# A change to a kernel

A Trainium2 kernel in Tile. Each change is traced through the code before it is run; then its result is given, and at the end why.

## The inputs

From the reference program:

~~~python
D_MODEL = 1024
BATCH = 1
SEQ = 1024
DEPTH = 1
FOX_HEAD_DIM = 64
FOX_HEADS = (D_MODEL // 2) // FOX_HEAD_DIM
FOX_WIDTH = FOX_HEADS * FOX_HEAD_DIM
RET_HEAD_DIM = 128
RET_HEADS = (D_MODEL - FOX_WIDTH) // RET_HEAD_DIM
RET_WIDTH = RET_HEADS * RET_HEAD_DIM
MIX_WIDTH = FOX_WIDTH + RET_WIDTH
D_FF = 256 * int(math.ceil(8 * D_MODEL / 3 / 256))
CONV_WIDTH = 3
Q_BLOCK = 128
RET_CHUNK = 128
ROPE_BASE = 10000.0
LN_EPS = 1e-5
GN_EPS = 1e-6
ALPHA = (2 * DEPTH) ** 0.25
BETA = (8 * DEPTH) ** -0.25
IN_SIZES = [FOX_WIDTH, FOX_WIDTH, FOX_WIDTH, FOX_HEADS,
            RET_WIDTH, RET_WIDTH, RET_WIDTH, RET_WIDTH]
IN_COLS = sum(IN_SIZES)
IN_SPLITS = [int(v) for v in np.cumsum(IN_SIZES)[:-1]]
kernel_name = "fox_retnet_hymba_deepnorm_adaln_layer"
_drawn_inputs = setup_inputs
def setup_inputs(seed: int = 0) -> dict:
    key = jax.random.key(seed)
    ks = jax.random.split(key, 16)
    f32 = jnp.float32
    x = jax.random.normal(ks[0], (BATCH, SEQ, D_MODEL), f32)
    c = jax.random.normal(ks[1], (BATCH, D_MODEL), f32)
    w_ada = jax.random.normal(ks[2], (DEPTH, D_MODEL, 6 * D_MODEL), f32) * D_MODEL ** -0.5
    b_ada = 0.01 * jax.random.normal(ks[3], (DEPTH, 6 * D_MODEL), f32)
    col_scale = np.ones((IN_COLS,), np.float32)
    fv0 = 2 * FOX_WIDTH
    col_scale[fv0:fv0 + FOX_WIDTH] = BETA
    rv0 = 3 * FOX_WIDTH + FOX_HEADS + 2 * RET_WIDTH
    col_scale[rv0:rv0 + RET_WIDTH] = BETA
    w_in = (jax.random.normal(ks[4], (DEPTH, D_MODEL, IN_COLS), f32)
            * D_MODEL ** -0.5 * jnp.asarray(col_scale))
    b_f = 2.0 + 0.1 * jax.random.normal(ks[5], (DEPTH, FOX_HEADS), f32)
    w_out = jax.random.normal(ks[6], (DEPTH, MIX_WIDTH, D_MODEL), f32) * MIX_WIDTH ** -0.5 * BETA
    ln1_g = 1.0 + 0.02 * jax.random.normal(ks[7], (DEPTH, D_MODEL), f32)
    ln1_b = 0.02 * jax.random.normal(ks[8], (DEPTH, D_MODEL), f32)
    w_up = jax.random.normal(ks[9], (DEPTH, D_MODEL, 2 * D_FF), f32) * D_MODEL ** -0.5 * BETA
    conv_w = jax.random.normal(ks[10], (DEPTH, CONV_WIDTH, 2 * D_FF), f32) * CONV_WIDTH ** -0.5
    conv_b = 0.02 * jax.random.normal(ks[11], (DEPTH, 2 * D_FF), f32)
    w_down = jax.random.normal(ks[12], (DEPTH, D_FF, D_MODEL), f32) * D_FF ** -0.5 * BETA
    ln2_g = 1.0 + 0.02 * jax.random.normal(ks[13], (DEPTH, D_MODEL), f32)
    ln2_b = 0.02 * jax.random.normal(ks[14], (DEPTH, D_MODEL), f32)
    return {"x": x, "c": c, "w_ada": w_ada, "b_ada": b_ada, "w_in": w_in,
            "b_f": b_f, "w_out": w_out, "ln1_g": ln1_g, "ln1_b": ln1_b,
            "w_up": w_up, "conv_w": conv_w, "conv_b": conv_b, "w_down": w_down,
            "ln2_g": ln2_g, "ln2_b": ln2_b}
def setup_inputs(seed=0):
    import zlib
    import numpy as np
    out = dict(_drawn_inputs(seed))
    spreads = {}
    factors = {'b_ada': 8.0,
     'b_f': 64.0,
     'ln1_g': 7.872,
     'ln1_b': 8.283,
     'conv_b': 8.0,
     'ln2_g': 7.517,
     'ln2_b': 7.871}
    for name, (base, spread) in spreads.items():
        noise = np.random.default_rng([zlib.crc32(name.encode()), seed]).standard_normal(out[name].shape)
        drawn = base * np.exp(spread * noise) if base else spread * noise
        out[name] = __import__('jax').numpy.asarray(drawn.astype(out[name].dtype))
    for name, factor in factors.items():
        out[name] = (out[name] * factor).astype(out[name].dtype)
    return out
~~~

## The kernel

This version passes the check below. Parts that the changes do not touch are left out, as marked.

~~~python
from contextlib import ExitStack
import concourse.bass as bass
import concourse.tile as tile
from concourse import mybir
from concourse.masks import make_identity
from concourse._compat import with_exitstack
F32 = mybir.dt.float32
F32R = mybir.dt.float32r
BF16 = mybir.dt.bfloat16
I32 = mybir.dt.int32
AF = mybir.ActivationFunctionType
ALU = mybir.AluOpType
P = 128
S = 1024
D = 1024
NT = S // P
ND = D // P
FH = 8
RH = 4
DFF = 2816
NFF = DFF // P
ALPHA = 2.0 ** 0.25
LN_EPS = 1e-5
GN_EPS = 1e-6
BIG = 1e30
# ... lines 26 to 50 left out
):
    nc = tc.nc
    PS = bass.MemoryType.PSUM
    cp = ctx.enter_context(tc.tile_pool(name="cp", bufs=1))
    sp = ctx.enter_context(tc.tile_pool(name="sp", bufs=1))
    dp = ctx.enter_context(tc.tile_pool(name="dp", bufs=1, space=bass.MemoryType.DRAM))
    NB = {"H": 16, "VM": 10, "R": 3, "X": 16, "S": 2, "T": 4}
    def slot(tag, shape, dtype, name):
        return sp.tile(shape, dtype, tag=tag, bufs=NB[tag], name=name)
    def tmp(shape, dtype, name):
        return sp.tile(shape, dtype, tag="T", bufs=4, name=name)
    def small(shape, name):
        return sp.tile(shape, F32, tag="s", bufs=24, name=name)
    def f(ap):
        return ap.bitcast(F32)
    ident = cp.tile([P, P], F32, tag="ident", name="ident")
    make_identity(nc, ident)
    identb = cp.tile([P, P], BF16, tag="identb", name="identb")
    nc.vector.tensor_copy(identb, ident)
    epsc = cp.tile([P, 1], F32, tag="epsc", name="epsc")
    nc.vector.memset(epsc, LN_EPS)
    ones = cp.tile([P, P], F32, tag="ones", name="ones")
    nc.vector.memset(ones, 1.0)
    maskb = cp.tile([P, P], BF16, tag="maskb", name="maskb")
# ... lines 75 to 79 left out
    tri = cp.tile([P, P], F32, tag="tri", name="tri")
# ... lines 81 to 85 left out
    cs = cp.tile([P, ND], F32, tag="cs", name="cs")
    nc.sync.dma_start(cs, cT)
    bcol = cp.tile([P, 4, ND], F32, tag="bcol", name="bcol")
    nc.sync.dma_start(bcol, b_cols)
    cse = small([P, ND], "cse")
    nc.scalar.activation(cse, cs, AF.Exp, scale=-1.0)
# ... lines 92 to 98 left out
    mod2 = cp.tile([P, 2, ND], F32, tag="mod2", name="mod2")
    g_row = cp.tile([P, D], F32, tag="g_row", name="g_row")
    def rsqrt(y, t, n, name):
        nc.vector.tensor_scalar(
            out=y.bitcast(I32), in0=t.bitcast(I32), scalar1=-0.5,
            scalar2=float(0x5F3759DF), op0=ALU.mult, op1=ALU.add,
        )
        w = small([P, n], f"w{name}")
        for _ in range(3):
            if n == 1:
                nc.vector.scalar_tensor_tensor(
                    out=w, in0=y, scalar=t, in1=y, op0=ALU.mult, op1=ALU.mult
                )
            else:
                nc.vector.tensor_tensor(out=w, in0=y, in1=y, op=ALU.mult)
                nc.vector.tensor_tensor(out=w, in0=w, in1=t, op=ALU.mult)
            nc.vector.tensor_scalar(
                out=w, in0=w, scalar1=-0.5, scalar2=1.5, op0=ALU.mult, op1=ALU.add
            )
            nc.vector.tensor_tensor(out=y, in0=y, in1=w, op=ALU.mult)
    ps = ctx.enter_context(tc.tile_pool(name="ps", bufs=1, space=PS))
    def bank2(name):
        return ps.tile([P, 1024], F32, tag="A", bufs=2, name=name)
    def bank(name):
        return ps.tile([P, 512], F32, tag="B", bufs=4, name=name)
    def bcast_rows(src, n):
        return bass.AP(tensor=src.tensor, offset=src.offset, ap=[[0, P], [1, n]])
    gates = dp.tile([2, D], F32, tag="gates", name="gates")
    def mod_part(m, k, st):
        if k == 0:
            st["acc"] = slot("VM", [P, D], F32, f"macc{m}")
        acc = st["acc"]
        a = st["a"]
        if k == 0:
            nc.vector.tensor_scalar(
                out=acc, in0=a, scalar1=cs[:, 0:1], scalar2=None, op0=ALU.mult
            )
        else:
            nc.vector.scalar_tensor_tensor(
                out=acc, in0=a, scalar=cs[:, k:k + 1], in1=acc,
                op0=ALU.mult, op1=ALU.add,
            )
    def mod_end(m, acc):
        if m < 2:
# ... lines 143 to 148 left out
            nc.vector.tensor_tensor(
                out=mod2[:, m, :], in0=pt[:, :ND], in1=bcol[:, 2 + m, :], op=ALU.add
            )
            return
        row = slot("R", [1, D], F32, f"grow{m}")
        nc.sync.dma_start(row, b_rows[m - 2:m - 1, :])
        for n in range(2):
            sl = slice(n * 512, (n + 1) * 512)
            pt = bank(f"mr{m}_{n}")
            nc.tensor.matmul(pt[0:1, :], ones[:, 0:1], acc[:, sl], start=True, stop=True)
            nc.vector.tensor_tensor(
                out=row[:, sl], in0=row[:, sl], in1=pt[0:1, :], op=ALU.add
            )
        nc.sync.dma_start(gates[m - 2:m - 1, :], row)
    hhi, hlo = [], []
    def ret_w(h, j, raw):
        tag = "X" if h % 2 == 0 else "VM"
        w = slot(tag, [P, 2, 512], F32R, f"wr{h}_{j}")
        nc.scalar.copy(w[:, 0, :], raw)
        eng = nc.vector if h == 1 else nc.gpsimd
        eng.tensor_tensor(out=w[:, 1, :], in0=raw, in1=f(w[:, 0, :]), op=ALU.subtract)
        return w
    def three(pt, ahi, alo, whi, wlo, start, stop):
        nc.tensor.matmul(pt, ahi, whi, start=start, stop=False)
        nc.tensor.matmul(pt, ahi, wlo, start=False, stop=False)
        nc.tensor.matmul(pt, alo, whi, start=False, stop=stop)
    blk = tc.block(name='r', schedule_with_timeline_sim=True)
    blk.__enter__()
    fa = [bank2(f"fa{i}") for i in range(2)]
    first = [fa[0][:, :512], fa[0][:, 512:], fa[1][:, :512], fa[1][:, 512:]]
    first += [bank(f"fb{i}") for i in range(3)]
    m1 = bank("m1")
    w0 = []
    mod1 = cp.tile([P, ND, 2], F32, tag="mod1", name="mod1")
    DIRECT = {0: 2, 1: 2}
    def h_slice(j):
        a = [slot("VM", [P, 4, 256], F32, f"ada1_{j}_{k}") for k in range(2)]
        for k in range(2):
            nc.sync.dma_start(a[k], ada1[j, :, 4 * k:4 * k + 4, :])
        xt = slot("X", [P, S], F32, f"xt{j}")
        nc.sync.dma_start(xt, xT[j * P:(j + 1) * P, :])
        raw = slot("R", [P, 512], F32, f"wrr0_{j}")
        nc.sync.dma_start(raw, w_ret[0, :, j, :])
        w0.append(ret_w(0, j, raw))
        acc = tmp([P, 256], F32, f"acc1_{j}")
        for k in range(ND - DIRECT.get(j, 0)):
            src = a[k // 4][:, k % 4, :]
            if k == 0:
                nc.vector.tensor_scalar(
                    out=acc, in0=src, scalar1=cs[:, 0:1], scalar2=None, op0=ALU.mult
                )
            else:
                nc.vector.scalar_tensor_tensor(
                    out=acc, in0=src, scalar=cs[:, k:k + 1], in1=acc,
                    op0=ALU.mult, op1=ALU.add,
                )
        return a, acc, xt
    def h_mod(j, a, acc, xt):
        pt = m1[:, 2 * j:2 * j + 2]
        for i in range(2):
# ... lines 209 to 223 left out
        sc, sh = mod1[:, j, 0:1], mod1[:, j, 1:2]
        nc.scalar.activation(hi, xt, AF.Identity, scale=sc, bias=sh)
        nc.scalar.activation(xt, xt, AF.Identity, scale=sc, bias=sh)
        nc.gpsimd.tensor_tensor(out=lo, in0=xt, in1=f(hi), op=ALU.subtract)
        hhi.append(hi)
        hlo.append(lo)
    hs = [h_slice(0), h_slice(1), h_slice(2)]
    h_mod(0, *hs[0])
    h_mod(1, *hs[1])
    for j in range(ND):
        if j + 3 < ND:
            hs.append(h_slice(j + 3))
        hi, lo = hhi[j], hlo[j]
        for c in range(7):
            if c == 3 and j + 2 < ND:
                h_mod(j + 2, *hs[j + 2])
            t = hi[:, c * P:(c + 1) * P]
            nc.tensor.matmul(first[c], t, w0[j][:, 0, :], start=(j == 0), stop=False)
            nc.tensor.matmul(first[c], t, w0[j][:, 1, :], start=False, stop=False)
        for c in range(7):
            nc.tensor.matmul(first[c], lo[:, c * P:(c + 1) * P], w0[j][:, 0, :],
                             start=False, stop=(j == ND - 1))
    tr = slot("S", [P, 2, NT, 64], F32, "trig")
    nc.sync.dma_start(tr, trig)
    dec = slot("S", [P, RH, P], F32, "dec")
    nc.sync.dma_start(dec, decay)
    rc = cp.tile([P, 3, RH], F32, tag="rc", name="rc")
    nc.sync.dma_start(rc, rcols)
    mixR = dp.tile([RH, P, S], F32, tag="mixR", name="mixR")
    def ret_load(h, j, ws):
        raw = slot("R", [P, 2, 512], F32, f"wrr{h}_{j}")
        nc.sync.dma_start(raw, w_ret[h, :, j:j + 2, :])
        ws.append(ret_w(h, j, raw[:, 0, :]))
        ws.append(ret_w(h, j + 1, raw[:, 1, :]))
    def ret_proj(h, c, ws, part, pt):
        if part == 0:
            pt = bank2(f"rp{h}_{c}")[:, :512]
        for j in range(4 * part, 4 * part + 4):
            three(pt, hhi[j][:, c * P:(c + 1) * P], hlo[j][:, c * P:(c + 1) * P],
                  ws[j][:, 0, :], ws[j][:, 1, :], j == 0, j == ND - 1)
        return pt
    def ret_evac(h, c, pt, st):
        row = st["st"][c // 2][:, c % 2, :]
        nc.scalar.copy(row, pt)
        qk = row[:, 0:256].rearrange("p (a b d) -> p a b d", a=2, b=2)
        cos = tr[:, 0, c, :]
        sb = tr[:, 1, c, :].unsqueeze(1).to_broadcast([P, 2, 64])
        t2 = tmp([P, 2, 2, 64], F32, f"rt{h}_{c}")
        nc.gpsimd.tensor_tensor(out=t2[:, :, 0, :], in0=qk[:, :, 1, :], in1=sb, op=ALU.mult)
        nc.gpsimd.tensor_tensor(out=t2[:, :, 1, :], in0=qk[:, :, 0, :], in1=sb, op=ALU.mult)
        nc.vector.tensor_tensor(
            out=qk, in0=qk, in1=cos.unsqueeze(1).unsqueeze(1).to_broadcast([P, 2, 2, 64]),
            op=ALU.mult,
        )
        nc.vector.tensor_tensor(
            out=qk[:, :, 0, :], in0=qk[:, :, 0, :], in1=t2[:, :, 0, :], op=ALU.subtract
        )
        nc.vector.tensor_tensor(
            out=qk[:, :, 1, :], in0=qk[:, :, 1, :], in1=t2[:, :, 1, :], op=ALU.add
        )
    def ret_a(h, c, st):
        row = st["st"][c // 2][:, c % 2, :]
        pq = bank(f"pq{h}_{c}")
        nc.tensor.transpose(pq[:, 0:128], row[:, 0:P], ident)
        nc.tensor.transpose(pq[:, 128:256], row[:, P:2 * P], ident)
        qkT = tmp([P, 256], F32, f"qkT{h}_{c}")
        nc.scalar.copy(qkT, pq[:, 0:256])
        st["qkT", c] = qkT
        if c < NT - 1:
            kz = sp.tile([P, P], F32, tag="kz", bufs=1, name=f"kz{h}_{c}")
            nc.vector.tensor_scalar(
                out=kz, in0=row[:, P:2 * P], scalar1=rc[:, 0, h:h + 1], scalar2=None,
                op0=ALU.mult,
            )
            st["kz"] = kz
    def ret_b(h, c, st):
        row = st["st"][c // 2][:, c % 2, :]
        qkT, v = st["qkT", c], row[:, 2 * P:3 * P]
        pS = bank(f"pS{h}_{c}")
        nc.tensor.matmul(pS[:, 0:128], qkT[:, 128:256], qkT[:, 0:128], start=True, stop=True)
        if c < NT - 1:
            nc.tensor.matmul(pS[:, 128:256], st["kz"], v, start=True, stop=True)
        sT = sp.tile([P, P], F32, tag="sT", bufs=1, name=f"sT{h}_{c}")
        nc.vector.tensor_tensor(out=sT, in0=pS[:, 0:128], in1=dec[:, h, :], op=ALU.mult)
        st["sT"] = sT
        if c < NT - 1:
            R = sp.tile([P, P], F32, tag="Rs", bufs=2, name=f"R{h}_{c}")
            if c == 0:
                nc.vector.tensor_copy(R, pS[:, 128:256])
            else:
                nc.vector.scalar_tensor_tensor(
                    out=R, in0=st["R"][-1], scalar=rc[:, 1, h:h + 1], in1=pS[:, 128:256],
                    op0=ALU.mult, op1=ALU.add,
                )
            st["R"].append(R)
    def ret_c(h, c, st):
        row = st["st"][c // 2][:, c % 2, :]
        q, k, v, g = (row[:, i * P:(i + 1) * P] for i in range(4))
        po = bank(f"po{h}_{c}")
        nc.tensor.matmul(po[:, 0:128], st["sT"], v, start=True, stop=(c == 0))
        if c > 0:
            nc.tensor.matmul(
                po[:, 0:128], st["qkT", c][:, 0:128], st["R"][c - 1], start=False, stop=True
            )
        bs = small([P, 6], f"bs{h}_{c}")
        nc.vector.bn_stats(out=bs, in_=po[:, 0:128])
        nc.scalar.copy(q, po[:, 0:128])
        nc.vector.bn_aggr(out=st["mv"][:, c, :], in_=bs)
        nc.scalar.activation(k, g, AF.Exp, scale=-1.0)
        nc.vector.tensor_scalar(out=k, in0=k, scalar1=1.0, scalar2=None, op0=ALU.add)
        nc.vector.reciprocal(k, k)
        nc.vector.tensor_tensor(out=g, in0=g, in1=k, op=ALU.mult)
    def ret_norm(h, st):
        t = small([P, NT], f"gt{h}")
        nc.vector.tensor_scalar(
            out=t, in0=st["mv"][:, :, 1], scalar1=rc[:, 2, h:h + 1], scalar2=None,
            op0=ALU.mult,
        )
        nc.vector.tensor_scalar(
            out=t, in0=t, scalar1=rc[:, 2, h:h + 1], scalar2=GN_EPS,
            op0=ALU.mult, op1=ALU.add,
        )
        r = small([P, NT], f"gr{h}")
        rsqrt(r, t, NT, f"g{h}")
        nc.vector.tensor_scalar(
            out=r, in0=r, scalar1=rc[:, 2, h:h + 1], scalar2=None, op0=ALU.mult
        )
        st["r"] = r
    def ret_gate(h, c, st):
        row = st["st"][c // 2][:, c % 2, :]
        o, g = row[:, 0:P], row[:, 3 * P:4 * P]
        nc.vector.tensor_scalar(
            out=o, in0=o, scalar1=st["mv"][:, c, 0:1], scalar2=st["r"][:, c:c + 1],
            op0=ALU.subtract, op1=ALU.mult,
        )
        nc.gpsimd.tensor_tensor(out=o, in0=o, in1=g, op=ALU.mult)
    def ret_out(h, half, st):
        pt = bank(f"py{h}_{half}")
        for i in range(4):
            c = half * 4 + i
            nc.tensor.transpose(
                pt[:, i * P:(i + 1) * P], st["st"][c // 2][:, c % 2, 0:P], ident
            )
        for q in range(2):
            yt = tmp([P, 256], F32, f"yt{h}_{half}_{q}")
            nc.scalar.copy(yt, pt[:, q * 256:(q + 1) * 256])
            s0 = half * 512 + q * 256
            nc.sync.dma_start(mixR[h, :, s0:s0 + 256], yt)
    wv = []
    def v_load(j):
        raw = slot("R", [P, 2, 520], F32, f"wvr{j}")
        nc.sync.dma_start(raw, w_v[:, j:j + 2, :])
        for i in range(2):
            w = slot("X", [P, 2, 520], F32R, f"wv{j + i}")
            nc.scalar.copy(w[:, 0, :], raw[:, i, :])
            nc.gpsimd.tensor_tensor(
                out=w[:, 1, :], in0=raw[:, i, :], in1=f(w[:, 0, :]), op=ALU.subtract
            )
            wv.append(w)
    sts = []
    def ret_state(h):
        sts.append({
            "st": [slot("X", [P, 2, 512], F32, f"rst{h}_{i}") for i in range(4)],
            "mv": sp.tile([P, NT, 2], F32, tag="mv", bufs=2, name=f"mv{h}"),
            "R": [],
        })
    mst = {}
    items = []
    OUT = {4: 0, 6: 1}
    for n in range(RH * NT):
        items.append((n, ret_a, n))
        if n > 0:
            items.append((n, ret_c, n - 1))
            c = n % NT
            if n >= NT:
                if c == 0:
                    items.append((n, ret_norm, n - 1))
                pair = range(2 * c - 2, 2 * c) if 1 <= c <= 4 else ()
                items += [(n, ret_gate, n - c - NT + k) for k in pair]
                if c in OUT:
                    items.append((n, ret_out, n - c - NT + OUT[c]))
        items.append((n, ret_b, n))
    last = RH * NT - 1
    head3 = last + 1 - NT
    items += [(last, ret_c, last), (last + 2, ret_norm, last)]
    items += [(last + 3 + k // 2, ret_gate, head3 + k) for k in range(NT)]
    items += [(last + 8, ret_out, head3), (last + 10, ret_out, head3 + 1)]
    def emit(m, count):
        if items and m - items[0][0] >= 2:
            count += 2
        while count > 0 and items and items[0][0] <= m:
            _, fn, n = items.pop(0)
            h, c = divmod(n, NT)
            if fn is ret_norm:
                fn(h, sts[h])
            elif fn in (ret_gate, ret_out):
                fn(h, c, sts[h])
            else:
                fn(h, c, sts[h])
                count -= 1
    def mod_load(n):
        m, k = divmod(n, ND)
        if m < 4:
            mst["next"] = slot("R", [P, D], F32, f"ada2_{m}_{k}")
            nc.sync.dma_start(mst["next"], ada2[m, k])
    def mod_piece(n):
        m, k = divmod(n, ND)
        if m < 4:
            mst["a"] = mst["next"]
            mod_load(n + 1)
            mod_part(m, k, mst)
            if k == ND - 1:
                mod_end(m, mst["acc"])
    ret_state(0)
    for c in range(7):
        ret_evac(0, c, first[c], sts[0])
    ws, nws = w0, []
    for j in range(0, ND, 2):
        ret_load(1, j, nws)
    mod_load(0)
    for m in range(NT - 1, RH * NT):
        h, c = divmod(m, NT)
        if c == 0:
            ret_state(h)
            ws, nws = nws, []
        pt = ret_proj(h, c, ws, 0, None)
        emit(m - 1, 2)
        ret_proj(h, c, ws, 1, pt)
        ret_evac(h, c, pt, sts[h])
        emit(m - 1, 1)
        if m >= NT:
            mod_piece(m - NT)
        if h > 0 and 3 <= c < 7:
            if h < RH - 1:
                ret_load(h + 1, 2 * (c - 3), nws)
            else:
                v_load(2 * (c - 3))
    blk.__exit__(None, None, None)
    def fox_w(h):
        raw = slot("R", [P, ND, P], F32, f"wqkr{h}")
        nc.sync.dma_start(raw, w_qk[h])
        whi = slot("X", [P, ND, P], F32R, f"wqh{h}")
        wlo = slot("X", [P, ND, P], F32R, f"wql{h}")
        nc.scalar.copy(whi, raw)
        for q in range(2):
            sl = slice(4 * q, 4 * q + 4)
            nc.vector.tensor_tensor(
                out=wlo[:, sl, :], in0=raw[:, sl, :], in1=f(whi[:, sl, :]), op=ALU.subtract
            )
        return whi, wlo
    bfb = cp.tile([P, FH], F32, tag="bfb", name="bfb")
    nc.sync.dma_start(bfb, bcast_rows(b_f, FH))
    L = cp.tile([P, NT, FH], F32, tag="L", name="L")
    V2 = [slot("VM", [P, NT, P], F32R, f"V2_{h}") for h in range(FH)]
    cum_d = dp.tile([64, P], F32, tag="cum_d", name="cum_d")
    def v_proj(c, n):
        n0, n1 = (0, 256) if n == 0 else (256, 520)
        pt = bank2(f"vp{c}_{n}") if c % 2 else bank(f"vp{c}_{n}")
        for j in range(ND):
            three(pt[:, :n1 - n0], hhi[j][:, c * P:(c + 1) * P],
                  hlo[j][:, c * P:(c + 1) * P],
                  wv[j][:, 0, n0:n1], wv[j][:, 1, n0:n1], j == 0, j == ND - 1)
        if n == 1:
            nc.vector.tensor_tensor(
                out=L[:, c, :], in0=pt[:, 256:264], in1=bfb, op=ALU.add
            )
        for i in range(4):
            h = 4 * n + i
            a, b = (0, 64) if h % 2 == 0 else (64, 0)
            nc.scalar.copy(V2[h][:, c, a:a + 64], pt[:, i * 64:(i + 1) * 64])
            nc.vector.tensor_tensor(
                out=V2[h][:, c, b:b + 64], in0=pt[:, i * 64:(i + 1) * 64],
                in1=f(V2[h][:, c, a:a + 64]), op=ALU.subtract,
            )
    def lt(name):
        return sp.tile([P, NT, FH], F32, tag="lt", bufs=4, name=name)
    def log_forget():
        e = lt("le")
        nc.scalar.activation(e, L, AF.Abs)
        nc.scalar.activation(e, e, AF.Exp, scale=-1.0)
        z = lt("lz")
        nc.vector.tensor_scalar(out=z, in0=e, scalar1=2.0, scalar2=None, op0=ALU.add)
        nc.vector.reciprocal(z, z)
        nc.vector.tensor_tensor(out=z, in0=z, in1=e, op=ALU.mult)
        z2 = lt("lz2")
        nc.vector.tensor_tensor(out=z2, in0=z, in1=z, op=ALU.mult)
        nc.vector.tensor_scalar(
            out=e, in0=z2, scalar1=1.0 / 17.0, scalar2=1.0 / 15.0, op0=ALU.mult, op1=ALU.add
        )
        for k in (13, 11, 9, 7, 5, 3, 1):
            nc.vector.tensor_tensor(out=e, in0=e, in1=z2, op=ALU.mult)
            nc.vector.tensor_scalar(
                out=e, in0=e, scalar1=1.0 / k, scalar2=None, op0=ALU.add
            )
        nc.vector.scalar_tensor_tensor(
            out=e, in0=e, scalar=2.0, in1=z, op0=ALU.mult, op1=ALU.mult
        )
        nc.vector.tensor_scalar(out=L, in0=L, scalar1=0.0, scalar2=None, op0=ALU.min)
        nc.vector.tensor_tensor(out=L, in0=L, in1=e, op=ALU.subtract)
        Lp = lt("lp")
        nc.vector.memset(Lp[:, 0, :], 0.0)
        for c in range(1, NT):
            nc.vector.tensor_tensor(
                out=Lp[:, c, :], in0=Lp[:, c - 1, :], in1=L[:, c - 1, :], op=ALU.add
            )
        return Lp
    def cum_forget(Lp):
        pc = bank("pcum")
        nc.tensor.matmul(pc[:, :64], tri, L.rearrange("p c h -> p (c h)"),
                         start=True, stop=False)
        nc.tensor.matmul(pc[:, :64], ones, Lp.rearrange("p c h -> p (c h)"),
                         start=False, stop=True)
        cum = lt("cum")
        cumr = cum.rearrange("p c h -> p (c h)").rearrange("p (h c) -> p h c", h=FH)
        nc.vector.tensor_copy(cumr, pc[:, :64].rearrange("p (c h) -> p h c", h=FH))
        return cum
    def cum_store(cum):
        pc = bank("pcumT")
        nc.tensor.transpose(pc[:64, :P], cum.rearrange("p c h -> p (c h)"), ident)
        cumT = tmp([64, P], F32, "cumT")
        nc.vector.tensor_copy(cumT, pc[:64, :P])
        nc.sync.dma_start(cum_d, cumT)
    for q in range(2 * NT):
        n, c = 1 - q // NT, q % NT
        v_proj(c, n)
        emit(RH * NT + q, 2)
        if q % 2 == 0:
            mod_piece(RH * NT - NT + q // 2)
        if q == 3:
            w = fox_w(0)
        if q == 9:
            Lp = log_forget()
        if q == 11:
            cum = cum_forget(Lp)
            nw = fox_w(1)
        if q == 12:
            cum_store(cum)
    mixF = {}
    def fox_alloc(h):
        t = {n: slot("X", [P, S], F32R, f"{n}{h}") for n in ("qh", "ql", "ks")}
        t["nb"] = slot("X" if h < 2 else "VM", [P, S], F32, f"nb{h}")
        nc.sync.dma_start(t["nb"], bass.AP(
            tensor=cum_d.tensor, offset=cum_d.offset + h * S, ap=[[0, P], [1, S]]))
        return t
    def fox_proj(h, w, T, t, part):
        whi, wlo = w
        qh, ql, ks = T["qh"], T["ql"], T["ks"]
        sl = slice(t * 512, (t + 1) * 512)
        if part == 0:
            T["pt"] = bank(f"qk{h}_{t}")
# ... lines 574 to 580 left out
        if part == 3:
            nc.scalar.activation(qh[:64, sl], pt[:64], AF.Copy, scale=-0.125)
            nc.scalar.copy(ks[:64, sl], pt[64:])
            nc.vector.scalar_tensor_tensor(
# ... lines 585 to 592 left out
    def fox_scores(h, i, T):
        qh, ql, ks, nb = T["qh"], T["ql"], T["ks"], T["nb"]
        span = (i + 1) * P
        tag = "S" if i % 2 == 0 else "R" if h < FH - 1 else "VM"
        Ssb = slot(tag, [P, S], F32, f"S{h}_{i}")
        cuts = [(0, min(max(span, 256), 512))]
        if span > 512:
            cuts.append((512, max(span, 768)))
        mn = small([P, 1], f"mn{h}_{i}")
        qs = slice(i * P, (i + 1) * P)
        pt = bank2(f"ps{h}_{i}")
        for k0, k1 in cuts:
            last = k0 <= i * P < k1
            nc.tensor.matmul(pt[:, k0:k1], qh[:, qs], ks[:, k0:k1], start=True, stop=False)
            nc.tensor.matmul(pt[:, k0:k1], ql[:, qs], ks[:, k0:k1],
                             start=False, stop=not last)
            if last:
                nc.tensor.matmul(pt[:, i * P:(i + 1) * P], identb, maskb,
                                 start=False, stop=True)
        nc.vector.tensor_tensor_reduce(
            out=Ssb[:, :span], in0=pt[:, :span], in1=nb[:, :span], scale=1.0, scalar=3e38,
            op0=ALU.add, op1=ALU.min, accum_out=mn,
        )
        den = small([P, 1], f"dn{h}_{i}")
        nc.scalar.activation(
            Ssb[:, :span], Ssb[:, :span], AF.Exp, scale=-1.0, bias=mn, accum_out=den,
        )
        nc.vector.reciprocal(den, den)
        nc.gpsimd.tensor_tensor(
            out=Ssb[:, :span], in0=Ssb[:, :span], in1=den.to_broadcast([P, span]),
# ... lines 623 to 625 left out
    PT = {}
    def fox_turn(h, i, Ssb):
        g, qo = divmod(i, 2)
        nkb = 2 * g + 2
        if qo == 0:
# ... lines 631 to 648 left out
    def fox_pv(h, g):
        odd = h % 2
        nkb = 2 * g + 2
        pts = PT.pop((h, g))
        pv = bank(f"pv{h}_{g}")
        for kb in range(nkb):
            for u in range(2):
                nc.tensor.matmul(
                    pv[:, :256], V2[h][:, kb, :], pts[kb // 4][u][:, kb % 4, :],
                    start=(kb == 0 and u == 0), stop=(kb == nkb - 1 and u == 1),
                )
        a, b = (0, 64) if not odd else (64, 0)
        dst = mixF[h // 4, g // 2][a:a + 64, (h // 2) % 2, (g % 2) * 256:(g % 2) * 256 + 256]
        nc.scalar.copy(dst, pv[b:b + 64, :256])
        nc.vector.tensor_tensor(out=dst, in0=pv[a:a + 64, :256], in1=dst, op=ALU.add)
    lnc = cp.tile([P, 2, ND], F32, tag="lnc", name="lnc")
    nc.sync.dma_start(lnc, ln1_cols)
    AB = cp.tile([P, 2, ND], F32, tag="AB", name="AB")
    nc.vector.tensor_tensor(out=AB, in0=lnc, in1=mod2[:, 0:1, :].to_broadcast([P, 2, ND]),
                            op=ALU.mult)
    nc.vector.tensor_tensor(out=AB[:, 1, :], in0=AB[:, 1, :], in1=mod2[:, 1, :], op=ALU.add)
    def ln_stats(acc, nm):
        bs = small([P, 2, 6], f"lbs{nm}")
        for n in range(2):
            nc.vector.bn_stats(out=bs[:, n, :], in_=acc[:, n * 512:(n + 1) * 512])
        mv = small([P, 2], f"lmv{nm}")
        nc.vector.bn_aggr(out=mv, in_=bs)
        r = small([P, 1], f"lr{nm}")
        nc.scalar.activation(r, mv[:, 1:2], AF.Sqrt, bias=epsc)
        nc.vector.reciprocal(r, r)
        return mv[:, 0:1], r
    def layer_norm_(acc, nm):
        mu, r = ln_stats(acc, nm)
        nb_ = small([P, 1], f"lnb{nm}")
        nc.vector.scalar_tensor_tensor(
            out=nb_, in0=mu, scalar=-1.0, in1=r, op0=ALU.mult, op1=ALU.mult
        )
        nc.scalar.activation(acc, acc, AF.Identity, scale=r, bias=nb_)
    accs = []
    h2 = {}
    lrow = {}
    def residual(i):
        if i % 4 == 0:
            for k in range(2):
                lrow[k] = slot("X" if i == 0 else "H", [P, D], F32, f"lrow{k}_{i}")
                nc.sync.dma_start(lrow[k], bcast_rows(ln_rows[k], D))
                nc.scalar.activation(lrow[k], lrow[k], AF.Copy, scale=ALPHA)
        nc.gpsimd.tensor_tensor(out=accs[i], in0=accs[i], in1=lrow[0], op=ALU.mult)
        nc.gpsimd.tensor_tensor(out=accs[i], in0=accs[i], in1=lrow[1], op=ALU.add)
    def h2_tiles(i):
        half, q0 = i // 4, (i % 4) * P
# ... lines 700 to 704 left out
        for q in range(2):
# ... lines 706 to 709 left out
            for jp in range(2 * q, 2 * q + 2):
                t_ = tmp([P, 2, P], F32, f"hf{i}_{jp}")
                for b in range(2):
                    j = 2 * jp + b
                    nc.scalar.activation(
                        t_[:, b, :], pt[:, (j % 4) * P:(j % 4 + 1) * P], AF.Identity,
                        scale=AB[:, 0, j:j + 1], bias=AB[:, 1, j:j + 1],
                    )
                dh = h2[jp, half, 0][:, :, q0:q0 + P]
# ... lines 719 to 723 left out
    def wo_load(m):
        wraw[m] = slot("X", [P, D], F32, f"wor{m}")
        nc.sync.dma_start(wraw[m], w_out[m * P:(m + 1) * P, :])
    def wo_split(m):
        raw = wraw[m]
        hi = slot("H", [P, D], F32R, f"woh{m}")
        lo = slot("H", [P, D], F32R, f"wol{m}")
        nc.scalar.copy(hi, raw)
        eng = nc.gpsimd if m in (1, 2, 3, 5) else nc.vector
        eng.tensor_tensor(out=lo, in0=raw, in1=f(hi), op=ALU.subtract)
        wo[m] = (hi, lo)
    sos, mxs, ops = {}, {}, {}
    def x_load(i):
        acc = slot("VM", [P, D], F32, f"acc{i}")
        nc.sync.dma_start(acc, x[i * P:(i + 1) * P, :])
        accs.append(acc)
    def op_load(i):
        so = slot("X" if i < 2 else "S", [P, S], F32, f"so{i}")
        sos[i] = so
        nc.sync.dma_start(
            so[:, 0:512].rearrange("p (h s) -> p h s", h=RH),
            mixR[:, :, i * P:(i + 1) * P].rearrange("h d s -> d h s"),
        )
# ... lines 747 to 760 left out
    def op_mm(i, m4):
        if m4 == 1:
            ops[i] = bank2(f"op{i}")
        s_ = mxs[i, m4]
        for n in range(2):
            sl = slice(n * 512, (n + 1) * 512)
            for m in range(4 * m4, 4 * m4 + 4):
                three(ops[i][:, sl], s_[:, 0, m % 4, :], s_[:, 1, m % 4, :],
                      wo[m][0][:, sl], wo[m][1][:, sl], m == 4, m == 3)
    def op_end(i):
        acc, t_ = accs[i], sos[i][:, 512:1024]
        for n in range(2):
            sl = slice(n * 512, (n + 1) * 512)
            nc.vector.tensor_tensor(out=t_, in0=ops[i][:, sl], in1=g_row[:, sl], op=ALU.mult)
            nc.vector.scalar_tensor_tensor(
                out=acc[:, sl], in0=acc[:, sl], scalar=ALPHA, in1=t_,
                op0=ALU.mult, op1=ALU.add,
            )
        layer_norm_(acc, f"a{i}")
    LAG = 3
    LOADS = {1: (4,), 2: (5, 6), 3: (7,), 4: (0,), 5: (1,), 6: (2,), 7: (3,)}
    SPLITS = {5: (4,), 6: (5,), 7: (6, 7), 8: (0, 1), 9: (2, 3)}
    T = {0: fox_alloc(0)}
# ... lines 784 to 787 left out
    def proj(h, i):
        if i < 3:
            fox_proj(h, w, T[h], 1, i + 1)
        elif h + 1 < FH:
            fox_proj(h + 1, w, T[h + 1], *divmod(i - 3, 4))
    for s_ in range(FH * NT + LAG + 1):
        h, i = divmod(s_, NT)
        if h < FH:
            if i == 0:
                if h % 4 == 0:
                    for half in range(2):
                        mixF[h // 4, half] = slot("VM", [P, 2, 512], F32, f"mixF{h // 4}_{half}")
            if i == 3:
                w = nw
                if h + 1 < FH:
                    T[h + 1] = fox_alloc(h + 1)
            if i >= 3:
                proj(h, i)
            Sb[s_] = fox_scores(h, i, T[h])
            if i == 4 and h + 2 < FH:
                nw = fox_w(h + 2)
        r = s_ - LAG - 1
        if r >= 0 and r % 2 == 1:
            fox_pv(r // NT, (r % NT) // 2)
        r = s_ - LAG
        if 0 <= r < FH * NT:
            fox_turn(r // NT, r % NT, Sb.pop(r))
        if h < FH and not (i >= 3):
            proj(h, i)
        if h == FH - 1 and i == 0:
            for q in range(2):
                op_load(q)
                op_split(q, 1)
            nc.sync.dma_start(g_row, bcast_rows(gates[0], D))
        if h == FH - 1:
            for m in LOADS.get(i, ()):
                wo_load(m)
            for m in SPLITS.get(i, ()):
                wo_split(m)
        if s_ == FH * NT:
            for m in SPLITS[8]:
                wo_split(m)
            for q in range(2):
                x_load(q)
            op_mm(0, 1)
        if s_ == FH * NT + 1:
            op_mm(1, 1)
            for m in SPLITS[9]:
# ... lines 836 to 848 left out
        if i > 0:
            h2_tiles(i - 1)
            if i - 1 < 4:
                residual(i - 1)
    def up_w(m, tag="R"):
        raw = slot(tag, [P, ND, P], F32, f"wur{m}")
        nc.sync.dma_start(raw, w_up[m])
        hi = slot("H", [P, ND, P], F32R, f"wuh{m}")
        lo = slot("H", [P, ND, P], F32R, f"wul{m}")
        nc.scalar.copy(hi, raw)
        nc.vector.tensor_tensor(out=lo, in0=raw, in1=f(hi), op=ALU.subtract)
        return hi, lo
    cw = cp.tile([P, 2 * NFF, 4], F32, tag="cw", name="cw")
    nc.sync.dma_start(cw, conv)
    def up_half(m, w, pt, t):
        whi, wlo = w
        o = pt[:, t * 512:(t + 1) * 512]
        for j in range(ND):
            hh = h2[j // 2, t, 0][:, j % 2, :]
            hl = h2[j // 2, t, 1][:, j % 2, :]
            nc.tensor.matmul(o, whi[:, j, :], hh, start=(j == 0), stop=False)
            nc.tensor.matmul(o, whi[:, j, :], hl, start=False, stop=False)
            nc.tensor.matmul(o, wlo[:, j, :], hh, start=False, stop=(j == ND - 1))
    def conv3(m, pt):
        y = slot("VM" if m < NFF else "S", [P, S], F32, f"y{m}")
        nc.scalar.activation(y, pt, AF.Identity, scale=cw[:, m, 2:3], bias=cw[:, m, 3:4])
        nc.vector.scalar_tensor_tensor(
            out=y[:, 1:], in0=pt[:, :S - 1], scalar=cw[:, m, 1:2], in1=y[:, 1:],
            op0=ALU.mult, op1=ALU.add,
        )
        nc.vector.scalar_tensor_tensor(
            out=y[:, 2:], in0=pt[:, :S - 2], scalar=cw[:, m, 0:1], in1=y[:, 2:],
            op0=ALU.mult, op1=ALU.add,
        )
        return y
    def up(ff):
        ys = []
        for u in range(2):
            m = u * NFF + ff
            pt = bank2(f"up{m}")
            for t in range(2):
                up_half(m, uw[ff][u], pt, t)
            ys.append(conv3(m, pt))
        return ys
    def geglu(ff, ya, yb):
        nc.scalar.activation(ya, ya, AF.Gelu)
        nc.vector.tensor_tensor(out=ya, in0=ya, in1=yb, op=ALU.mult)
        gh = slot("H", [P, S], F32R, f"gh{ff}")
        gl = slot("H", [P, S], F32R, f"gl{ff}")
        nc.scalar.copy(gh, ya)
        nc.vector.tensor_tensor(out=gl, in0=ya, in1=f(gh), op=ALU.subtract)
        gs[ff] = (gh, gl)
    def down_w(ff):
        tag = "X" if ff >= NFF - 3 else "H"
        raw = slot("R", [P, D], F32, f"wdr{ff}")
        nc.sync.dma_start(raw, w_down[ff * P:(ff + 1) * P, :])
        nc.gpsimd.tensor_tensor(out=raw, in0=raw, in1=g_row, op=ALU.mult)
        hi = slot(tag, [P, D], F32R, f"wdh{ff}")
        lo = slot(tag, [P, D], F32R, f"wdl{ff}")
        nc.scalar.copy(hi, raw)
        nc.vector.tensor_tensor(out=lo, in0=raw, in1=f(hi), op=ALU.subtract)
        wd[ff] = (hi, lo)
    def down_tile(i, ffs, sums=None):
        for n in range(2):
            sl = slice(n * 512, (n + 1) * 512)
            pt = bank(f"dn{i}_{n}_{ffs[0]}")
            for q, ff in enumerate(ffs):
                gh, gl = gs[ff]
                three(pt, gh[:, i * P:(i + 1) * P], gl[:, i * P:(i + 1) * P],
                      wd[ff][0][:, sl], wd[ff][1][:, sl], q == 0, q == len(ffs) - 1)
            if sums is None:
                nc.vector.tensor_tensor(
                    out=accs[i][:, sl], in0=accs[i][:, sl], in1=pt, op=ALU.add
                )
            else:
                nc.vector.tensor_tensor_reduce(
                    out=accs[i][:, sl], in0=accs[i][:, sl], in1=pt, scale=1.0,
                    scalar=(0.0 if n == 0 else sums[:, 0:1]), op0=ALU.add, op1=ALU.add,
                    accum_out=sums[:, n:n + 1],
                )
    def finish1(i):
        nmu = small([P, 1], f"fm{i}")
        nc.vector.tensor_scalar(
            out=nmu, in0=fin[i][:, 1:2], scalar1=-1.0 / D, scalar2=None, op0=ALU.mult
        )
        sq = slot("S", [P, D], F32, f"fsq{i}")
        ss = small([P, 1], f"fs{i}")
        nc.scalar.activation(sq, accs[i], AF.Square, bias=nmu, accum_out=ss)
        nc.scalar.activation(ss, ss, AF.Sqrt, scale=1.0 / D, bias=epsc)
# ... lines 938 to 965 left out
    def up_w2(ff):
        if ff < NFF:
            uw[ff] = (up_w(ff), up_w(NFF + ff))
# ... lines 969 to 973 left out
    def up_step(ff):
        ys = up(ff)
        up_w2(ff + 1)
        geglu(ff, *ys)
# ... lines 978 to 1020 left out
    rc = np.stack([zeta, gch, xi], axis=1)
    return trig.astype(f32), dec.astype(f32), rc.astype(f32)
def kernel(**inputs):
# ... lines 1024 to 1032 left out
    trig, dec, rc = _tables()
# ... lines 1034 to 1060 left out
    for name, v in arrs.items():
        v = np.ascontiguousarray(v)
        arrays[f"in_{name}_dram"] = v
        args.append(nc.dram_tensor(f"in_{name}_dram", v.shape, mybir.dt.from_np(v.dtype), kind="ExternalInput").ap())
    args.append(nc.dram_tensor("out_0_dram", (S, D), F32, kind="ExternalOutput").ap())
# ... lines 1066 to 1070 left out
~~~

## The check

Each version is built for the chip and then run in the instruction-level simulator with its race detector on. The run must end, and the outputs must be finite and agree with the reference within bounds. A version can fail by a data race, a semaphore race, a deadlock, NaN or inf, wrong values, a read of memory that it has not written, or a refusal by the build. The simulator fills memory that was never written with NaN and refuses most reads of bytes that still belong to an earlier tile. Tile gives a tile its slot at its first write; tiles of one tag take their slots in the order in which the code first writes them, while other ready work may be reordered; a deadlock over slots is found when the kernel is built.

## Change 1, to the kernel above

~~~diff
--- before.py
+++ after.py
@@ -185,7 +185,7 @@
         a = [slot("VM", [P, 4, 256], F32, f"ada1_{j}_{k}") for k in range(2)]
         for k in range(2):
             nc.sync.dma_start(a[k], ada1[j, :, 4 * k:4 * k + 4, :])
-        xt = slot("X", [P, S], F32, f"xt{j}")
+        xt = slot("VM" if j < 6 else "S", [P, S], F32, f"xt{j}")
         nc.sync.dma_start(xt, xT[j * P:(j + 1) * P, :])
         raw = slot("R", [P, 512], F32, f"wrr0_{j}")
         nc.sync.dma_start(raw, w_ret[0, :, j, :])
@@ -249,6 +249,12 @@
     nc.sync.dma_start(dec, decay)
     rc = cp.tile([P, 3, RH], F32, tag="rc", name="rc")
     nc.sync.dma_start(rc, rcols)
+    bfb = cp.tile([P, FH], F32, tag="bfb", name="bfb")
+    nc.sync.dma_start(bfb, bcast_rows(b_f, FH))
+    lnc = cp.tile([P, 2, ND], F32, tag="lnc", name="lnc")
+    nc.sync.dma_start(lnc, ln1_cols)
+    cw = cp.tile([P, 2 * NFF, 4], F32, tag="cw", name="cw")
+    nc.sync.dma_start(cw, conv)
     mixR = dp.tile([RH, P, S], F32, tag="mixR", name="mixR")
     def ret_load(h, j, ws):
         raw = slot("R", [P, 2, 512], F32, f"wrr{h}_{j}")
@@ -290,7 +296,7 @@
         nc.scalar.copy(qkT, pq[:, 0:256])
         st["qkT", c] = qkT
         if c < NT - 1:
-            kz = sp.tile([P, P], F32, tag="kz", bufs=1, name=f"kz{h}_{c}")
+            kz = sp.tile([P, P], F32, tag="kz", bufs=2, name=f"kz{h}_{c}")
             nc.vector.tensor_scalar(
                 out=kz, in0=row[:, P:2 * P], scalar1=rc[:, 0, h:h + 1], scalar2=None,
                 op0=ALU.mult,
@@ -303,11 +309,11 @@
         nc.tensor.matmul(pS[:, 0:128], qkT[:, 128:256], qkT[:, 0:128], start=True, stop=True)
         if c < NT - 1:
             nc.tensor.matmul(pS[:, 128:256], st["kz"], v, start=True, stop=True)
-        sT = sp.tile([P, P], F32, tag="sT", bufs=1, name=f"sT{h}_{c}")
+        sT = sp.tile([P, P], F32, tag="sT", bufs=2, name=f"sT{h}_{c}")
         nc.vector.tensor_tensor(out=sT, in0=pS[:, 0:128], in1=dec[:, h, :], op=ALU.mult)
         st["sT"] = sT
         if c < NT - 1:
-            R = sp.tile([P, P], F32, tag="Rs", bufs=2, name=f"R{h}_{c}")
+            R = sp.tile([P, P], F32, tag="Rs", bufs=3, name=f"R{h}_{c}")
             if c == 0:
                 nc.vector.tensor_copy(R, pS[:, 128:256])
             else:
@@ -318,7 +324,7 @@
             st["R"].append(R)
     def ret_c(h, c, st):
         row = st["st"][c // 2][:, c % 2, :]
-        q, k, v, g = (row[:, i * P:(i + 1) * P] for i in range(4))
+        q, v = row[:, 0:P], row[:, 2 * P:3 * P]
         po = bank(f"po{h}_{c}")
         nc.tensor.matmul(po[:, 0:128], st["sT"], v, start=True, stop=(c == 0))
         if c > 0:
@@ -329,6 +335,9 @@
         nc.vector.bn_stats(out=bs, in_=po[:, 0:128])
         nc.scalar.copy(q, po[:, 0:128])
         nc.vector.bn_aggr(out=st["mv"][:, c, :], in_=bs)
+    def ret_swish(h, c, st):
+        row = st["st"][c // 2][:, c % 2, :]
+        k, g = row[:, P:2 * P], row[:, 3 * P:4 * P]
         nc.scalar.activation(k, g, AF.Exp, scale=-1.0)
         nc.vector.tensor_scalar(out=k, in0=k, scalar1=1.0, scalar2=None, op0=ALU.add)
         nc.vector.reciprocal(k, k)
@@ -388,39 +397,34 @@
             "R": [],
         })
     mst = {}
-    items = []
-    OUT = {4: 0, 6: 1}
+    A0, N0, O0, O1 = 3, 5, 7, 11
+    todo = {}
+    def at(t, fn, h, c):
+        todo.setdefault(t, []).append((fn, h, c))
     for n in range(RH * NT):
-        items.append((n, ret_a, n))
-        if n > 0:
-            items.append((n, ret_c, n - 1))
-            c = n % NT
-            if n >= NT:
-                if c == 0:
-                    items.append((n, ret_norm, n - 1))
-                pair = range(2 * c - 2, 2 * c) if 1 <= c <= 4 else ()
-                items += [(n, ret_gate, n - c - NT + k) for k in pair]
-                if c in OUT:
-                    items.append((n, ret_out, n - c - NT + OUT[c]))
-        items.append((n, ret_b, n))
-    last = RH * NT - 1
-    head3 = last + 1 - NT
-    items += [(last, ret_c, last), (last + 2, ret_norm, last)]
-    items += [(last + 3 + k // 2, ret_gate, head3 + k) for k in range(NT)]
-    items += [(last + 8, ret_out, head3), (last + 10, ret_out, head3 + 1)]
-    def emit(m, count):
-        if items and m - items[0][0] >= 2:
-            count += 2
-        while count > 0 and items and items[0][0] <= m:
-            _, fn, n = items.pop(0)
-            h, c = divmod(n, NT)
-            if fn is ret_norm:
+        h, c = divmod(n, NT)
+        ta = max(2 * n + A0, 2 * NT - 2 + n)
+        late = ta == 2 * n + A0
+        tb = ta + 1
+        t_c = tb + (2 if late else 1)
+        at(t_c, ret_c, h, c)
+        at(tb, ret_b, h, c)
+        at(ta, ret_a, h, c)
+        at(t_c + 1, ret_swish, h, c)
+    for h in range(RH):
+        t = 2 * NT * (h + 1) + N0
+        at(t, ret_norm, h, None)
+        for c in range(NT):
+            at(t + 1 + c, ret_gate, h, c)
+        at(t + O0, ret_out, h, 0)
+        at(t + O1, ret_out, h, 1)
+    RANK = (ret_c, ret_b, ret_a, ret_swish, ret_norm, ret_gate, ret_out)
+    def emit(t):
+        for fn, h, c in sorted(todo.pop(t, []), key=lambda e: RANK.index(e[0])):
+            if c is None:
                 fn(h, sts[h])
-            elif fn in (ret_gate, ret_out):
-                fn(h, c, sts[h])
             else:
                 fn(h, c, sts[h])
-                count -= 1
     def mod_load(n):
         m, k = divmod(n, ND)
         if m < 4:
@@ -447,10 +451,10 @@
             ret_state(h)
             ws, nws = nws, []
         pt = ret_proj(h, c, ws, 0, None)
-        emit(m - 1, 2)
+        emit(2 * m)
         ret_proj(h, c, ws, 1, pt)
         ret_evac(h, c, pt, sts[h])
-        emit(m - 1, 1)
+        emit(2 * m + 1)
         if m >= NT:
             mod_piece(m - NT)
         if h > 0 and 3 <= c < 7:
@@ -471,8 +475,6 @@
                 out=wlo[:, sl, :], in0=raw[:, sl, :], in1=f(whi[:, sl, :]), op=ALU.subtract
             )
         return whi, wlo
-    bfb = cp.tile([P, FH], F32, tag="bfb", name="bfb")
-    nc.sync.dma_start(bfb, bcast_rows(b_f, FH))
     L = cp.tile([P, NT, FH], F32, tag="L", name="L")
     V2 = [slot("VM", [P, NT, P], F32R, f"V2_{h}") for h in range(FH)]
     cum_d = dp.tile([64, P], F32, tag="cum_d", name="cum_d")
@@ -546,7 +548,7 @@
     for q in range(2 * NT):
         n, c = 1 - q // NT, q % NT
         v_proj(c, n)
-        emit(RH * NT + q, 2)
+        emit(2 * RH * NT + q)
         if q % 2 == 0:
             mod_piece(RH * NT - NT + q // 2)
         if q == 3:
@@ -661,8 +663,6 @@
         dst = mixF[h // 4, g // 2][a:a + 64, (h // 2) % 2, (g % 2) * 256:(g % 2) * 256 + 256]
         nc.scalar.copy(dst, pv[b:b + 64, :256])
         nc.vector.tensor_tensor(out=dst, in0=pv[a:a + 64, :256], in1=dst, op=ALU.add)
-    lnc = cp.tile([P, 2, ND], F32, tag="lnc", name="lnc")
-    nc.sync.dma_start(lnc, ln1_cols)
     AB = cp.tile([P, 2, ND], F32, tag="AB", name="AB")
     nc.vector.tensor_tensor(out=AB, in0=lnc, in1=mod2[:, 0:1, :].to_broadcast([P, 2, ND]),
                             op=ALU.mult)
@@ -858,8 +858,6 @@
         nc.scalar.copy(hi, raw)
         nc.vector.tensor_tensor(out=lo, in0=raw, in1=f(hi), op=ALU.subtract)
         return hi, lo
-    cw = cp.tile([P, 2 * NFF, 4], F32, tag="cw", name="cw")
-    nc.sync.dma_start(cw, conv)
     def up_half(m, w, pt, t):
         whi, wlo = w
         o = pt[:, t * 512:(t + 1) * 512]
~~~

### Trace

1. The hunks, in order.
- `h_slice`: `xt` moves from tag X (16 slots) to VM (10 slots) for j<6 and to S (2 slots) for j=6,7.
- The loads of `bfb`, `lnc`, `cw` move up into block 'r'; pool `cp`, same shapes.
- `kz` bufs 1→2, `sT` 1→2, `Rs` 2→3.
- `ret_c` loses the swish; new `ret_swish` writes the `k` and `g` columns of `row`.
- The `items` queue becomes a time table `todo` with A0=3, N0=5, O0=7, O1=11, sorted by `RANK`.
- Main loop calls `emit(2*m)` and `emit(2*m+1)`.
- Three hunks remove the old `bfb`, `lnc`, `cw` loads.
- The `v_proj` loop calls `emit(64+q)`.

2. Is every time emitted? m=7..31 emits t=14..63; q=0..15 emits 64..79. The smallest entry is `ta`=max(3,14)=14. The largest is `ret_out(3,1)` at 64+5+11=80. Rechecked: h=3 gives t=2·8·4+5=69, and 69+11=80. The last call is `emit(2 * RH * NT + q)` with q=15, which is t=79. Entry 80 lies outside the emitted range.

3. Is there another `emit` call? The diff changes the two main-loop calls and the one in the `v_proj` loop. A surviving call with two arguments would not fit `emit(t)`, and the diff adds no new call. So `ret_out(3, 1, sts[3])` is never traced. For the other heads: h=0 t=21, outs at 28 and 32; h=1 t=37, outs 44 and 48; h=2 t=53, outs 60 and 64; h=3 half 0 at 76. All of these are emitted.

4. What goes with it? `ret_out(h, half)` holds the only printed write of `mixR`: `nc.sync.dma_start(mixR[h, :, s0:s0 + 256], yt)` with `s0 = half*512 + q*256`. `mixR[3, :, 512:1024]` gets no writer. `op_load(i)` reads `mixR[:, :, i * P:(i + 1) * P]` for all four heads. For i=0..3 the columns 0:512 are written. For i=4..7 head 3 is unwritten DRAM, which lands in `so[:, 384:512]`. The calls `op_load(4..7)` and `op_split` are left out; the printed `op_mm`, `op_end` and `residual` index all token tiles through `sos[i]`, which only `op_load` sets.

5. How does that read show? The simulator fills never-written memory with NaN. The tile `mixR` is written elsewhere (seven of eight halves), in a DRAM pool with one buffer under its own tag, so no earlier tile owns those bytes. If the check does not stop at the DMA, it copies NaN into `so`; `op_mm` contracts over it, so `ops[i]`, `accs[i]` for tokens 512..1023 and the outputs turn NaN. `layer_norm_` would then feed the NaN variance to `Sqrt`. The root is a read of unwritten memory; whether the checker stops at the DMA or at the NaN is the open question. Any build failure would come earlier, so slots are tested next.

6. Order within the table. For n≤10, `ta`=14+n, `tb`=15+n, `t_c`=16+n. At n=11: 2n+3=25=14+11, late, so `ta`=25, `tb`=26, `t_c`=28. Chunk n is evacuated before `emit(2n+1)`. n=7: evac before 15, `ta`=21. n=10: evac before 21, `ta`=24. n=31: `ta`=65, after the loop. Every `ret_a` follows its evacuation.

7. Is `st["sT"]` overwritten before `ret_c` takes it? Early: `ret_c(n)` at 16+n shares t with `ret_b(n+1)`, and `RANK` puts `ret_c` first. Late: `ret_c(n)` at 2n+6 equals `tb(n+1)`=2n+6, again `ret_c` first. n=10: `ret_c` at 26 with `ret_b(11)`. For `st["kz"]`: `ret_b(n)` at 15+n shares t with `ret_a(n+1)`, and `ret_b` ranks first. Both handles name the right tile.

8. Swish, norm, gate, out. `ret_swish(n)` overwrites `k` at `t_c`+1, after `ret_a` read it. Head 0: last `ret_c(7)` at 23, but `ret_norm(0)` is at t=16+5=21. `ret_norm` reads `st["mv"][:, :, 1]` for all eight chunks. `ret_c(n)` at 16+n: n=5 at 21 (ranked before norm), n=6 at 22, n=7 at 23. So `mv0[:, 6:8, :]` is read before `bn_aggr` writes it. Tile orders by trace order, so those writes come after the read.

9. Following that read. `mv0` is the first tile of tag mv, so its slot was never written: the read takes NaN into `t[:, 6:8]`. `rsqrt` converts bit patterns for the seed, then `w*t` is NaN, so `r[:, 6:8]` is NaN. `ret_gate(0,6)` at 28 and `(0,7)` at 29 write NaN into `o`; `ret_out(0,1)` at 32 stores it to `mixR[0, :, 768:1024]`. This precedes step 4's fault.

10. The later heads. h=1: last n=15, `t_c`=36, norm at 37; in order. Gate c at 38+c; swish(15) at 37. `ret_out(1,0)` at 44 follows gates 0..3 (41); `ret_out(1,1)` at 48 follows gate 7 at 45. h=3: `ret_c(31)` 68, norm 69. Head 0 gates: gate c at 22+c, swish c at 17+c, in order. `mv` has 2 slots: `mv2` is first written at `ret_c(16)`=38, `mv0` last read at 29.

11. VM slots in the prologue. Three `h_slice` calls now take 3×(2+1)=9 of 10 slots. After `h_mod(0)`, `h_mod(1)` six are releasable; `h_slice(3)` takes three, `h_mod(2)` is traced at c==3. Each later trip up to j=5 adds at most three and frees those of slice j+2, so at most slices j+2 and j+3 are unfinished: at most six slots. The middle of `h_mod` is left out. S: `xt6`, `xt7` are freed by `h_mod(6)`, `h_mod(7)` at j=4,5, before `tr` and `dec` are written.

12. Tag T (4 slots): `qkT(n)` lives from `ta` to `t_c`, two or three alive; `t2` and `yt` have readers traced right after their writes. PSUM B: `first[4..6]` are evacuated before t=14; `pq`, `pS`, `po` are read within their functions. X slots: head 1 weights sit in VM; `rst0` (4) is freed at 32, when `rst2` starts. Before m=16: `rst0` 4 + `rst1` 4 + head 2 weights 8 = 16 once `w0` is freed at m=7. `ret_evac(2,0)` writes `rst2_0` after `emit(32)`, which frees `rst0_2`, `rst0_3`; `rst0_0`, `rst0_1` went at 28. At m=24: `emit(44)` freed two `rst1`, head 2 weights end at m=23. `v_load` at m=27..30 adds 8 to `rst2` and `rst3`: 16, and `rst2` halves free at 60 and 64. `fox_w(0)` at q=3 needs two: 8+4 held. No cycle shows.

13. Space grows by 3×512 = 1536 bytes per partition, and three `cp` tiles are live earlier. The full total cannot be formed from the printed lines, so a refusal remains a small possibility.

14. Weighing. Two faults hold on every schedule. First met: `ret_norm(0)` at t=21 reads `mv0[:, 6:8, 1]` before `ret_c(0,6)` and `ret_c(0,7)` write it. Second: `ret_out(3,1)` at t=80 is never emitted and `op_load` reads unwritten `mixR`. Both touch fresh memory that no earlier tile owned, which the simulator fills with NaN rather than refuses. The forecast is NaN arising at `ret_norm(0)` and reaching the output, with a report of an unwritten read as the close alternative.

Verdict before the run: it produces NaN or inf (chance of passing: 2 in 100).

### Result

The version read memory that it had not written, or went out of bounds.

~~~text
RuntimeError: Attempt to read data for sbuf tensor mv0_528 (id: 92) accessed memory that's partially uninitialized
~~~

## Trying a fix

Step 8 found it: `mv0` in the message is read by `ret_norm(0)` at t=21, while `ret_c` writes chunks 6 and 7 at t=22 and 23. The norm must start no earlier than 23. Steps 2 and 3 found the dropped entry 80; it must fall within 79.

~~~diff
--- before.py
+++ after.py
@@ -398,5 +398,5 @@
         })
     mst = {}
-    A0, N0, O0, O1 = 3, 5, 7, 11
+    A0, N0, O0, O1 = 3, 5, 7, 10
     todo = {}
     def at(t, fn, h, c):
@@ -413,5 +413,5 @@
         at(t_c + 1, ret_swish, h, c)
     for h in range(RH):
-        t = 2 * NT * (h + 1) + N0
+        t = max(2 * NT * (h + 1) + N0, 3 * NT - 1)
         at(t, ret_norm, h, None)
         for c in range(NT):
~~~

`ret_norm(0)` moves to t=23, where `RANK` puts `ret_c(0,7)` first; other heads keep 37, 53 and 69. Every second `ret_out` comes at t+10, after gate 7 at t+8, so head 3 ends at 79 and is emitted. Head 0 outputs at 30 and 33: `rst0_0` and `rst0_1` free before `rst2_0` at m=16, the other two before m=20. No tile grows. The left-out lines are the remaining risk. Chance of passing: 90 in 100.

The patched version passed the check.

The run confirms the two edits together; it tests neither alone, and the patched version was not run on a chip. The patch cures both faults: head 0's norm waits for all its chunks, and the last `ret_out` is emitted. It puts head 0's norm and gates two entries later in the table; the norms and gates of the other heads keep their times. For the dropped entry, one more `emit` call, for time 80, after the `v_proj` loop was another place.

## Why change 1 failed

The rule that decides the case comes from the message: a read of partly unwritten SBUF by a VectorE instruction, such as the `tensor_scalar` in `ret_norm`, is refused. The code supplies the order, since a read traced before a write cannot depend on it. In the original kernel the `items` queue held `ret_norm` behind the head's last `ret_c`.

The dropped entry, whose effect was not run, follows from the code: a table entry past the last `emit` is never traced.

By the code, a chip would be harmed too (not run): head 0, tokens 768 to 1023, would be scaled from stale bytes.

The trace in hindsight. The forecast was right on failure and place, but wrong on the kind: the run stopped at the read, not at a NaN. Step 8 decided the cause; its times recount correctly.

Step 9 is false: "the read takes NaN into `t[:, 6:8]`". The read was refused as partially uninitialized.

Step 14 is false: "fills with NaN rather than refuses". The read of the never-written bytes of `mv0` was refused.

Step 4 is false where it says that `op_mm`, `op_end` and `residual` index the token tiles "through `sos[i]`". Of the three, only `op_end` names `sos`; `op_mm` reads `mxs[i, m4]` and `residual` reads `accs[i]`.

Step 5's open question, about a DMA read of the unwritten part of `mixR`, stays open, since the run stopped before that read. The failing run also settles step 13's space doubt and the slot doubts of steps 11 and 12, since that kernel built; the patched version built and passed with its new times. Step 4 rested on left-out `op_load` calls, step 11 on left-out lines of `h_mod`.

To carry over. When an ordered queue becomes a table of times, compute for every head, the irregular first one included, the time of the last writer against the time of a reader that spans the whole tile, and the largest entry against the last `emit`. Here a compute read of a partly written SBUF tile was refused at the read, before any NaN could spread.
